# A change to a kernel

A Trainium2 kernel in raw Bass. Each change is traced through the code before it is run; then its result is given, and at the end why.

## The inputs

From the reference program:

~~~python
D_MODEL = 1024
BATCH = 1
SEQ = 256
DEPTH = 2
DEC_BATCH = 1
DEC_SEQ = 256
PAST_LEN = 128
GLA_HEADS = 4
GLA_DK = 64
GLA_DV = 128
GLA_KW = GLA_HEADS * GLA_DK
GLA_WIDTH = GLA_HEADS * GLA_DV
GLA_GATE_RANK = 16
GLA_GATE_TEMP = 16.0
GLA_CHUNK = 64
HY_WIDTH = D_MODEL - GLA_WIDTH
HY_ORDER = 2
HY_DIRS = 2
HY_SHORT = 3
HY_BANDS = 8
HY_EMB = 1 + 2 * HY_BANDS
HY_FFN = 64
HY_N_FILT = HY_ORDER * HY_DIRS * HY_WIDTH
HY_FAST_DECAY = 0.3
HY_SLOW_DECAY = 1.5
HY_DECAY_TARGET = 1e-2
D_FF = -(-8 * D_MODEL // (3 * 256)) * 256
NORM_EPS = 1e-6
IN_SIZES = (GLA_KW, GLA_KW, GLA_WIDTH, GLA_WIDTH, 2 * GLA_GATE_RANK, (HY_ORDER + 1) * HY_WIDTH)
IN_WIDTH = sum(IN_SIZES)
kernel_name = "hybrid_gla_hyena_encoder"
_drawn_inputs = setup_inputs
def setup_inputs(seed: int = 0) -> dict:
    key = jax.random.key(seed)
    keys = jax.random.split(key, 26)
    def nrm(i, shape, scale):
        return scale * jax.random.normal(keys[i], shape, jnp.float32)
    L = DEPTH
    return {
        'x_prompt': nrm(0, (BATCH, SEQ, D_MODEL), 1.0),
        'x_sample': nrm(1, (DEC_BATCH, DEC_SEQ, D_MODEL), 1.0),
        'norm_mix': 1.0 + nrm(2, (L, D_MODEL), 0.02),
        'w_in': nrm(3, (L, D_MODEL, IN_WIDTH), D_MODEL ** -0.5),
        'gla_wg_f': nrm(4, (L, GLA_GATE_RANK, GLA_KW), GLA_GATE_RANK ** -0.5),
        'gla_bg_f': nrm(5, (L, GLA_KW), 0.1),
        'gla_wg_b': nrm(6, (L, GLA_GATE_RANK, GLA_KW), GLA_GATE_RANK ** -0.5),
        'gla_bg_b': nrm(7, (L, GLA_KW), 0.1),
        'gla_norm': 1.0 + nrm(8, (L, GLA_DV), 0.02),
        'hy_conv_w': nrm(9, (L, HY_SHORT, (HY_ORDER + 1) * HY_WIDTH), 0.5),
        'hy_conv_b': nrm(10, (L, (HY_ORDER + 1) * HY_WIDTH), 0.02),
        'hy_w1': nrm(11, (L, HY_EMB, HY_FFN), HY_EMB ** -0.5),
        'hy_b1': nrm(12, (L, HY_FFN), 0.1),
        'hy_freq1': 1.0 + nrm(13, (L, HY_FFN), 0.02),
        'hy_w2': nrm(14, (L, HY_FFN, HY_FFN), HY_FFN ** -0.5),
        'hy_b2': nrm(15, (L, HY_FFN), 0.1),
        'hy_freq2': 1.0 + nrm(16, (L, HY_FFN), 0.02),
        'hy_w3': nrm(17, (L, HY_FFN, HY_N_FILT), 0.01),
        'hy_skip': nrm(18, (L, HY_ORDER, HY_WIDTH), 0.1),
        'hy_norm': 1.0 + nrm(19, (L, HY_WIDTH), 0.02),
        'w_out': nrm(20, (L, D_MODEL, D_MODEL), D_MODEL ** -0.5),
        'norm_ffn': 1.0 + nrm(21, (L, D_MODEL), 0.02),
        'w_gate': nrm(22, (L, D_MODEL, D_FF), D_MODEL ** -0.5),
        'w_up': nrm(23, (L, D_MODEL, D_FF), D_MODEL ** -0.5),
        'w_down': nrm(24, (L, D_FF, D_MODEL), D_FF ** -0.5),
        'norm_final': 1.0 + nrm(25, (D_MODEL,), 0.02),
    }
def setup_inputs(seed=0):
    import zlib
    import numpy as np
    out = dict(_drawn_inputs(seed))
    spreads = {}
    factors = {'gla_bg_f': 3.488,
     'gla_bg_b': 3.5,
     'gla_norm': 5.228,
     'hy_freq1': 3.156,
     'hy_freq2': 2.682,
     'hy_norm': 2.991,
     'norm_ffn': 2.913,
     'norm_final': 2.812}
    for name, (base, spread) in spreads.items():
        noise = np.random.default_rng([zlib.crc32(name.encode()), seed]).standard_normal(out[name].shape)
        drawn = base * np.exp(spread * noise) if base else spread * noise
        out[name] = jnp.asarray(drawn.astype(out[name].dtype))
    for name, factor in factors.items():
        out[name] = (out[name] * factor).astype(out[name].dtype)
    return out
~~~

## The kernel

This version passes the check below. Parts that the changes do not touch are left out, as marked.

~~~python
import math
from contextlib import ExitStack
import numpy as np
import concourse.bass as bass
from concourse import mybir
F32 = mybir.dt.float32
F32R = mybir.dt.float32r
U8 = mybir.dt.uint8
ALU = mybir.AluOpType
ACT = mybir.ActivationFunctionType
P = 128
D_MODEL, SEQ, NSEQ, DEPTH = 1024, 256, 2, 2
TOK = SEQ * NSEQ
HEADS, DK, DV, RANK, TEMP = 4, 64, 128, 16, 16.0
HY, ORDERS = 512, 2
EMB, FFN_HY = 17, 64
D_FF = 2816
EPS = 1e-6
KT = D_MODEL // P
FT = D_FF // P
CT = HY // P
TT = TOK // P
HALF = D_MODEL // 2
U_GLR = 0
U_OUT = 25
U_FFN = U_OUT + KT
U_DOWN = U_FFN + 2 * FT
UNITS = U_DOWN + FT
RING, RAW = 3, 2
KINDS = (("glr", 0), ("q", 0), ("q", 1), ("k", 0), ("k", 1), ("v", 0), ("hv", 0), ("hv", 1), ("hv", 2), ("hv", 3),
         ("v", 1), ("x1", 0), ("x1", 1), ("x1", 2), ("x1", 3), ("v", 2), ("v", 3),
         ("x2", 0), ("x2", 1), ("x2", 2), ("x2", 3), ("r", 0), ("r", 1), ("r", 2), ("r", 3))
BRANCH = {"hv": 0, "x1": CT, "x2": 2 * CT}
EVACS = [sum(k in ("q", "k", "v", "r") for k, _ in KINDS[:t + 1]) for t in range(U_OUT)]
CONVS = [sum(k in BRANCH for k, _ in KINDS[:t + 1]) for t in range(U_OUT)]
GROUP = 3
OUT_BANKS = ((2, 3), (4, 5), (0, 1), (6, 7))
DOWN_BANKS = ((6, 7), (0, 1), (2, 3), (4, 5))
START_BANKS = ((2, 3), (4, 5), (2, 3), (4, 5))
FREE_BANKS = (0, 1, 6, 7)
LEVELS = (128, 64, 32, 16, 8, 4, 2, 1)
MASKED = (16, 8, 4, 2, 1)
STEPS = ((0,), (1, 2, 3), (4, 5), (6, 7))
STEP_OF = (0, 1, 1, 1, 2, 2, 3, 3)
FACT = 6
LA, LC = 2, 4
V_AT = {(6, 0): 0, (11, 1): 1, (16, 0): 2, (17, 0): 3}
T_AT = {(10, 0): 0, (12, 0): 1, (16, 1): 2, (19, 1): 3}
D_AT = {(10, 1): 0, (11, 0): 1, (15, 0): 2, (15, 1): 3, (18, 1): 4, (19, 0): 5, (21, 0): 6, (21, 1): 7}
B_AT = {(13, 0): 0, (14, 1): 1, (17, 1): 2, (18, 0): 3, (20, 0): 4, (20, 1): 5, (22, 1): 6, (23, 0): 7}
C_CW = 0
C_CB = C_CW + 3 * 12
C_GN = C_CB + 12
C_BG = C_GN + 1
C_HN = C_BG + HEADS
# ... lines 56 to 59 left out
C_Z = C_F2 + 1
C_MISC = C_Z + HEADS * P
# ... lines 62 to 64 left out
N_PAR = C_W3 + ORDERS * HY
SKIP_ROW = 64
K_ID = 0
K_FEAT = K_ID + P + P // 2
K_DFT = K_FEAT + SEQ
K_INV = K_DFT + 4 * 2 * P
K_WIN = K_INV + 4 * SEQ
N_CST = K_WIN + 2 * HY
COMPS = 4
F_NET1, F_NET2, F_W3A, F_W3B = 5, 8, 11, 14
class Signal:
    def __init__(self, sem, per_layer):
        self.sem, self.per_layer = sem, per_layer
    def at(self, L, n):
        return L * self.per_layer + n
class Steps:
    def __init__(self, sem):
        self.sem, self.n = sem, 0
    def next(self):
        self.n += 1
        return self.n
def build(nc, x_d, units_d, par_d, cst_d, mask_d, gain_d, y_d):
    with ExitStack() as ctx:
        base = (nc.sbuf_base + 63) // 64 * 64
        place = [base]
        def sb(name, cols, dt=F32, at=None):
            size = cols * (1 if dt == U8 else 4)
            off = at
            if at is None:
                off = place[0]
                place[0] += (size + 31) // 32 * 32
            return nc.alloc_sbuf_tensor_at(name, [P, cols], dt, offset=off)
        def sem(name):
            return ctx.enter_context(nc.semaphore(name))
# ... lines 99 to 106 left out
        par = sb("par", N_PAR)
# ... lines 108 to 116 left out
        prod = sb("prod", 2 * HY, at=xs_at + 8 * HY)[:, :].rearrange("p (r c) -> p r c", r=2)
        sq = sb("sq", 2 * D_MODEL, at=xs_at)[:, :].rearrange("p (s c t) -> p s c t", s=NSEQ, c=CT)
        sg = sb("sg", 2 * TOK, at=xs_at)[:, :].rearrange("p (r t) -> p r t", r=2)
        hid = sb("hid", 2 * TOK, at=xs_at + 8 * TOK)[:, :].rearrange("p (r t) -> p r t", r=2)
# ... lines 121 to 124 left out
        cum_at = place[0]
        cum = sb("cum", HEADS * TOK)[:, :].rearrange("p (h t) -> p h t", h=HEADS)
        bt = sb("bt", HEADS * TOK)[:, :].rearrange("p (h t) -> p h t", h=HEADS)
        ring_at = place[0]
        ring = sb("ring", FACT * TOK)[:, :].rearrange("p (r t) -> p r t", r=FACT)
        amat = sb("amat", 4 * SEQ)[:, :].rearrange("p (k s j i) -> p k s j i", k=2, s=NSEQ, j=2)
        vt_at = place[0]
        v_tok = sb("v_tok", HEADS * TOK)[:, :].rearrange("p (h t c) -> p h t c", h=HEADS, t=TT)
# ... lines 133 to 150 left out
        zlog = u[:, 0:HEADS]
        zneg = v_tok.rearrange("p h t c -> p h (t c)")
        silu_r = kf[:, 0]
        rstd = kf[:, 1, 0]
# ... lines 155 to 159 left out
        mask_f = sb("mask_f", 2 * len(MASKED) * P, at=vt_at)[:, :]
        u_seq = u.rearrange("p c (s t) -> p c s t", s=NSEQ)
        ident = cst[:, K_ID:K_ID + P]
        feat = cst[0:EMB, K_FEAT:K_FEAT + SEQ]
# ... lines 164 to 167 left out
        ps = ctx.enter_context(nc.psum_tensor("ps", [P, 8, TOK], F32))
        def norm_banks(b):
            return START_BANKS if b == 0 else OUT_BANKS if b % 2 else DOWN_BANKS
        s_x = [sem(f"s_x{tt}") for tt in range(TT)]
        s_id, s_win, s_dft, s_inv, s_mask = sem("s_id"), sem("s_win"), sem("s_dft"), sem("s_inv"), sem("s_mask")
# ... lines 173 to 207 left out
        kfc = Signal(sem("s_kfc"), 8)
        zp = Signal(sem("s_zp"), 4)
        zabs = Signal(sem("s_zabs"), 4)
        zln = Signal(sem("s_zln"), 4)
        zmin = Signal(sem("s_zmin"), 4)
        scan = Signal(sem("s_scan"), 4)
        btd = Signal(sem("s_btd"), 4)
        evac = Signal(sem("s_evac"), 12)
        mid = Signal(sem("s_mid"), 12)
# ... lines 217 to 241 left out
        def lvl(h, l):
            return h * len(LEVELS) + l
        def step_at(n):
            return divmod(n, len(STEPS)) if 0 <= n < HEADS * len(STEPS) else None
        def split(t, s):
            return t.rearrange("p (n e s) -> p n e s", e=2, s=s)
        def half(n):
            return slice(HALF * n, HALF * n + HALF)
        def tok(tt):
            return slice(P * tt, P * tt + P)
        block = ctx.enter_context(nc.Block())
        @block.sync
        def _(sp):
            def load_unit(g):
                if g >= RAW:
                    sp.wait_ge(s_lo, g - RAW + 1)
                sp.dma_start(w_raw[:, g % RAW], units_d[g]).then_inc(s_raw[g % RAW], 16)
# ... lines 259 to 287 left out
        def _(act):
            def hi_unit(g):
                if g >= DEPTH * UNITS:
                    return
                act.wait_ge(s_raw[g % RAW], (g // RAW + 1) * 16)
                if g >= RING:
                    act.wait_ge(s_unit, g - RING + 1)
                nc.scalar.activation(w_hi[:, g % RING], w_raw[:, g % RAW], ACT.Copy).then_inc(s_hi, 1)
            def x_square(b, tt):
                for n in range(2):
                    if b == 0:
                        act.wait_ge(s_x[tt], 16)
                        junk = g12[:, D_MODEL * tt + HALF * n:D_MODEL * tt + HALF * n + HALF]
                    else:
                        act.wait_ge(xres.sem, xres.at(b - 1, 2 * tt + n + 1))
                        junk = ps[:, norm_banks(b)[tt][n], :]
                    nc.scalar.activation(junk, x[:, tt, half(n)], ACT.Square,
                                         accum_out=ss[:, 2 * tt + n:2 * tt + n + 1]).then_inc(xsq.sem, 1)
            def x_root(b, tt):
                act.wait_ge(xpre.sem, xpre.at(b, tt + 1))
                act.wait_ge(xsq.sem, xsq.at(b, 2 * tt + 2))
                nc.scalar.activation(rs[:, tt:tt + 1], ss[:, 2 * tt + 1:2 * tt + 2], ACT.Sqrt,
                                     bias=rs[:, TT + tt:TT + tt + 1], scale=1.0 / D_MODEL).then_inc(xrt.sem, 1)
            def x_round(b, tt):
                for n in range(2):
                    act.wait_ge(xt.sem, xt.at(b, 2 * tt + n + 1))
                    nc.scalar.activation(h_hi[:, 4 * n:4 * n + 4, tok(tt)],
                                         ps[:, norm_banks(b)[tt][n], :].rearrange("p (k t) -> p k t", k=4),
                                         ACT.Copy).then_inc(xhi.sem, 1)
            def round_tile(L, n):
                act.wait_ge(normed.sem, normed.at(L, n + 1))
                dst, src = (mg_hi[:, n], silu_r[:, n]) if n < HEADS else (mh_hi[:, n - HEADS], u[:, 8 + n - HEADS])
                nc.scalar.activation(dst, src, ACT.Copy).then_inc(ahi.sem, 1)
            def sine_of(L, n, dst, rows):
                act.wait_ge(turned.sem, turned.at(L, n + 1))
                nc.scalar.activation(dst[0:rows, :], arg[0:rows, :], ACT.Sin).then_inc(sine.sem, 1)
            def filter_copy(L, a, b):
                for n in range(a, b):
                    act.wait_ge(kfp.sem, kfp.at(L, n + 1))
                    nc.scalar.activation(kf[:, n // COMPS, n % COMPS], ps[:, 6 + n % 2, :], ACT.Copy)\
                        .then_inc(kfc.sem, 1)
            def gate_logs(L):
                for h in range(HEADS):
                    act.wait_ge(zp.sem, zp.at(L, h + 1))
                    nc.scalar.activation(zlog[:, h], ps[:, 2 + h, :], ACT.Abs,
                                         bias=par[:, C_BG + h:C_BG + h + 1]).then_inc(zabs.sem, 1)
                for h in range(HEADS):
                    act.wait_ge(zabs.sem, zabs.at(L, h + 1))
                    a = acs.next()
                    nc.scalar.activation(zlog[:, h], zlog[:, h], ACT.Exp, scale=-1.0).then_inc(acs.sem, 1)
                return a
            def gate_logs_end(L, a):
                for h in range(HEADS):
                    act.wait_ge(acs.sem, a - (HEADS - 1 - h))
                    nc.scalar.activation(zlog[:, h], zlog[:, h], ACT.Ln, bias=1.0).then_inc(zln.sem, 1)
            def evacuate(L, t):
                b = ps[:, t % 2, :]
                act.wait_ge(s_unit, L * UNITS + t + 1)
                kind, i = KINDS[t]
                if kind == "glr":
                    nc.scalar.activation(glr_t[:, :], b, ACT.Copy).then_inc(glrt.sem, 1)
                elif kind in ("q", "k"):
                    scale, fwd, bwd = (DK ** -0.5, g2, g1) if kind == "q" else (1.0, g1, g2)
                    for n in range(2):
                        h = 2 * i + n
                        rows = slice(DK * n, DK * n + DK)
                        nc.scalar.activation(fwd[0:DK, h], b[rows], ACT.Copy, scale=scale)
                        last = nc.scalar.activation(bwd[DK:P, h], b[rows], ACT.Copy, scale=scale)
                    last.then_inc(evac.sem, 1)
                elif kind == "v":
                    nc.scalar.activation(u[:, 8 + i], b, ACT.Copy).then_inc(evac.sem, 1)
                elif kind == "r":
                    if i == 0:
                        act.wait_ge(prd.sem, prd.at(L, 4))
                    nc.scalar.activation(silu_r[:, i], b, ACT.Silu).then_inc(evac.sem, 1)
                else:
                    c = BRANCH[kind] + i
                    if kind == "x2":
                        act.wait_ge(vtp.sem, vtp.at(L, HEADS))
                    nc.scalar.activation(u[:, c], b, ACT.Identity, bias=par[:, C_CB + c:C_CB + c + 1],
                                         scale=par[:, C_CW + 12 + c:C_CW + 13 + c]).then_inc(mid.sem, 1)
            def factors(L, slot):
                hp = step_at(slot - 4)
                if hp:
                    for l in STEPS[hp[1]]:
                        n = lvl(hp[0], l)
                        act.wait_ge(expo.sem, expo.at(L, n + 1))
                        nc.scalar.activation(ring[:, n % FACT], ring[:, n % FACT], ACT.Exp,
                                             scale=1.0 / TEMP).then_inc(fact.sem, 1)
            def cross_level(L, h):
                act.wait_ge(pair.sem, pair.at(L, 4 * h + 1))
                if h:
                    act.wait_ge(op_.sem, op_.at(L, h))
                nc.scalar.activation(amat[:, 1, :, 0], ps[:, LC, 0:SEQ].rearrange("p (s i) -> p s i", s=NSEQ), ACT.Copy)
                nc.scalar.activation(amat[:, 1, :, 1], ps[:, LC + 1, 0:SEQ].rearrange("p (s i) -> p s i", s=NSEQ),
                                     ACT.Copy).then_inc(cross.sem, 1)
            def big_levels(L, h):
                act.wait_ge(pair.sem, pair.at(L, 4 * h + 2))
                a = acs.next()
                nc.scalar.activation(amat[:, 0].rearrange("p s j i -> p (s j i)"), ps[:, LA, :], ACT.Copy)\
                    .then_inc(acs.sem, 1)
                act.wait_ge(acs.sem, a)
                bw = ps[:, LA + 1, :].rearrange("p (s j i) -> p s j i", s=NSEQ, j=2)
                for rows, cols in ((slice(64, P), slice(0, 64)), (slice(32, 64), slice(0, 32)),
                                   (slice(96, P), slice(64, 96))):
                    last = nc.scalar.activation(amat[rows, 0, :, :, cols], bw[rows, :, :, cols], ACT.Copy)
                last.then_inc(big.sem, 1)
            def v_copy(L, h):
                act.wait_ge(vtp.sem, vtp.at(L, h + 1))
                if h == 0:
                    act.wait_ge(scan.sem, scan.at(L, HEADS))
                nc.scalar.activation(v_tok[:, h].rearrange("p t c -> p (t c)"), ps[:, 6 + h % 2, :],
                                     ACT.Copy).then_inc(vtc.sem, 1)
            def o_copy(L, h):
                act.wait_ge(op_.sem, op_.at(L, h + 1))
                nc.scalar.activation(v_tok[:, h].rearrange("p t c -> p (t c)"), ps[:, LA, :], ACT.Copy)\
                    .then_inc(oc.sem, 1)
                nc.scalar.activation(ps[:, LA, :], ps[:, LA, :], ACT.Square).then_inc(osq.sem, 1)
            def turn_copy(L, i):
                for t in range(2):
                    act.wait_ge(utp.sem, utp.at(L, 2 * i + t + 1))
                    nc.scalar.activation(u_tok[:, t], ps[:, 6 + t, :], ACT.Copy).then_inc(utc.sem, 1)
            def hyena_square(L, s):
                if s == 0:
                    act.wait_ge(gated.sem, gated.at(L, 6))
                    act.wait_ge(ufp.sem, ufp.at(L, 8))
                else:
                    act.wait_ge(gated.sem, gated.at(L, 8))
                    act.wait_ge(yfd.sem, yfd.at(L, 8))
                nc.scalar.activation(sq[:, s], u[:, 8:12, SEQ * s:SEQ * s + SEQ], ACT.Square).then_inc(sqd.sem, 1)
# ... lines 418 to 436 left out
            filter_copy(0, 7, 8)
            x_round(0, 3)
            hi_unit(1)
            for L in range(DEPTH):
                for slot in range(U_OUT):
                    factors(L, slot)
                    hi_unit(L * UNITS + slot + 2)
                    if (slot - 1, 1) in V_AT:
                        v_copy(L, V_AT[slot - 1, 1])
                    if (slot - 1, 1) in T_AT:
                        turn_copy(L, T_AT[slot - 1, 1])
                    for h in range(HEADS):
                        if slot == 4 * h + 5:
                            cross_level(L, h)
                        if slot == 4 * h + 6:
                            big_levels(L, h)
                        if slot == 4 * h + 9:
                            o_copy(L, h)
                    if slot == 21:
                        act.wait_ge(o_ms.sem, o_ms.at(L, 1))
                        nc.scalar.activation(oss[:, :], oss[:, :], ACT.Sqrt).then_inc(o_rms.sem, 1)
                    if slot == 22:
                        hyena_square(L, 0)
                    if slot == 24:
                        hyena_square(L, 1)
                        round_tile(L, 0)
                        round_tile(L, 1)
                    if (slot, 0) in V_AT:
                        v_copy(L, V_AT[slot, 0])
                    if (slot, 0) in T_AT:
                        turn_copy(L, T_AT[slot, 0])
                    if slot == 1:
                        a = gate_logs(L)
                    evacuate(L, slot)
                    if L and slot < 3:
                        filter_copy(L, (3, 5, 7)[slot], (5, 7, 8)[slot])
                    if slot == 1:
                        gate_logs_end(L, a)
                round_tile(L, 2)
                round_tile(L, 3)
                hi_unit(L * UNITS + U_OUT + 2)
                hi_unit(L * UNITS + U_OUT + 3)
                act.wait_ge(hy_inv.sem, hy_inv.at(L, 1))
                nc.scalar.activation(rstd, rstd, ACT.Sqrt).then_inc(hy_rms.sem, 1)
                round_tile(L, 4)
                round_tile(L, 5)
                hi_unit(L * UNITS + U_OUT + 4)
                round_tile(L, 6)
                round_tile(L, 7)
                for k in range(5, KT):
                    hi_unit(L * UNITS + U_OUT + k)
                b, nxt = 2 * L + 1, L * UNITS + U_FFN
                x_square(b, 0)
                x_root(b, 0)
                x_square(b, 1)
                x_root(b, 1)
                x_round(b, 0)
                x_square(b, 2)
                x_root(b, 2)
                x_round(b, 1)
                x_square(b, 3)
                x_root(b, 3)
                hi_unit(nxt)
                x_round(b, 2)
                x_round(b, 3)
                hi_unit(nxt + 1)
                for f in range(FT):
                    g = L * UNITS + U_FFN + 2 * f
                    hi_unit(g + 2)
                    act.wait_ge(s_unit, g + 1)
# ... lines 507 to 510 left out
                    act.wait_ge(hidn.sem, hidn.at(L, f + 1))
                    nc.scalar.activation(hid_hi[:, f], hid[:, f % 2], ACT.Copy).then_inc(hhi.sem, 1)
                    if L + 1 < DEPTH:
                        if f == F_NET1 + 1:
# ... lines 515 to 543 left out
        def _(pool):
            def lo_unit(g):
                if g >= DEPTH * UNITS:
                    return
                pool.wait_ge(s_hi, g + 1)
                nc.gpsimd.tensor_tensor(w_lo[:, g % RING], w_raw[:, g % RAW], w_hi[:, g % RING].bitcast(F32),
                                        ALU.subtract).then_inc(s_lo, 1)
            def rest_tile(L, n):
                pool.wait_ge(ahi.sem, ahi.at(L, n + 1))
                if n < HEADS:
                    lo, src, hi = mg_lo[:, n], silu_r[:, n], mg_hi[:, n]
                else:
                    lo, src, hi = mh_lo[:, n - HEADS], u[:, 8 + n - HEADS], mh_hi[:, n - HEADS]
                nc.gpsimd.tensor_tensor(lo, src, hi.bitcast(F32), ALU.subtract).then_inc(alo.sem, 1)
            def exponents(L, slot):
                hp = step_at(slot - 3)
                if not hp:
                    return
                h, p = hp
                if p == 0:
                    pool.wait_ge(btd.sem, btd.at(L, h + 1))
                for l in STEPS[p]:
                    s, n = LEVELS[l], lvl(h, l)
# ... lines 567 to 569 left out
                    elif l == 4:
                        pool.wait_ge(zp.sem, zp.at(L, HEADS))
                    d, b = split(ring[:, n % FACT], s), split(bt[:, h], s)
                    m = cum[:, h, s - 1:TOK:2 * s].unsqueeze(2).to_broadcast([P, TOK // (2 * s), s])
                    nc.gpsimd.tensor_tensor(d[:, :, 0], m, b[:, :, 0], ALU.subtract)
                    nc.gpsimd.tensor_tensor(d[:, :, 1], b[:, :, 1], m, ALU.subtract).then_inc(expo.sem, 1)
            def sums(L, n):
                pool.wait_ge(prd.sem, prd.at(L, n + 1))
                d = n % 2
                re, im = spec[:, 2 * d], spec[:, 2 * d + 1]
                nc.gpsimd.tensor_tensor(re, re, prod[:, 0], ALU.subtract)
                nc.gpsimd.tensor_tensor(im, im, prod[:, 1], ALU.add).then_inc(yfd.sem, 1)
            nc.gpsimd.memset(ones[:, :], 1.0).then_inc(s_ones, 1)
            lo_unit(0)
# ... lines 584 to 613 left out
        def _(v):
            def x_add(b, tt):
                for n in range(2):
                    if n == 0:
                        v.wait_ge(outp.sem, outp.at(b - 1, tt + 1))
                    nc.vector.tensor_tensor(x[:, tt, half(n)], x[:, tt, half(n)], ps[:, norm_banks(b)[tt][n], :],
                                            ALU.add).then_inc(xres.sem, 1)
            def x_mean(b, tt):
                v.wait_ge(xsq.sem, xsq.at(b, 2 * tt + 1))
                nc.vector.tensor_scalar(rs[:, TT + tt:TT + tt + 1], ss[:, 2 * tt:2 * tt + 1], 1.0 / D_MODEL, EPS,
                                        ALU.mult, ALU.add).then_inc(xpre.sem, 1)
            def x_scale(b, tt):
                v.wait_ge(xrt.sem, xrt.at(b, tt + 1))
# ... lines 627 to 639 left out
            def x_rest(b, tt, n):
                v.wait_ge(xhi.sem, xhi.at(b, 2 * tt + n + 1))
                nc.vector.tensor_tensor(h_lo[:, 4 * n:4 * n + 4, tok(tt)],
                                        ps[:, norm_banks(b)[tt][n], :].rearrange("p (k t) -> p k t", k=4),
                                        h_hi[:, 4 * n:4 * n + 4, tok(tt)].bitcast(F32),
                                        ALU.subtract).then_inc(xlo.sem, 1)
# ... lines 646 to 662 left out
            def reduce_turn(L, n, rows, bank, b, f):
# ... lines 664 to 667 left out
                    v.wait_ge(sine.sem, sine.at(L, n))
                a = dve.next()
                nc.vector.tensor_scalar(t, ps[0:rows, bank, 0:SEQ], par[0:rows, b:b + 1], par[0:rows, f:f + 1],
                                        ALU.add, ALU.mult).then_inc(dve.sem, 1)
                v.wait_ge(dve.sem, a)
                magic = 1.5 * 2.0 ** 23
                a = dve.next()
                nc.vector.tensor_scalar(k, t, 1.0 / (2 * math.pi), magic, ALU.mult, ALU.add).then_inc(dve.sem, 1)
                v.wait_ge(dve.sem, a)
                a = dve.next()
                nc.vector.tensor_scalar(k, k, -magic, None, ALU.add).then_inc(dve.sem, 1)
                v.wait_ge(dve.sem, a)
                for c in TURN_PARTS:
                    a = dve.next()
                    nc.vector.scalar_tensor_tensor(out=t, in0=k, scalar=-c, in1=t, op0=ALU.mult,
                                                   op1=ALU.add).then_inc(dve.sem, 1)
                    v.wait_ge(dve.sem, a)
                nc.vector.tensor_scalar(t, t, PI_BELOW, -PI_BELOW, ALU.min, ALU.max).then_inc(turned.sem, 1)
            def hidden_pair(L):
                v.wait_ge(sine.sem, sine.at(L, 2))
                nc.vector.tensor_copy(hid_b[L][0:FFN_HY, :], hid_a[L][0:FFN_HY, :])
                a = dve.next()
                nc.vector.tensor_scalar(hid_b[L][FFN_HY:P, :], hid_a[L][FFN_HY:P, :], -1.0, None, ALU.mult)\
                    .then_inc(dve.sem, 1)
                v.wait_ge(dve.sem, a)
                nc.vector.memset(hid_a[L][FFN_HY:P, 0:1], 0.0).then_inc(hidab.sem, 1)
            def window(L, o):
                for n in range(4):
                    t, k = divmod(n, 2)
                    v.wait_ge(abp.sem, abp.at(L, 4 * o + n + 1))
                    nc.vector.tensor_tensor(ab[o][:, t, k], ps[:, FREE_BANKS[n], :], win[:, t], ALU.mult)\
                        .then_inc(abw.sem, 1)
            def gate_sums(L, h):
                v.wait_ge(zabs.sem, zabs.at(L, h + 1))
                nc.vector.tensor_scalar(zneg[:, h], ps[:, 2 + h, :], par[:, C_BG + h:C_BG + h + 1], 0.0,
                                        ALU.add, ALU.min).then_inc(zmin.sem, 1)
                v.wait_ge(zln.sem, zln.at(L, h + 1))
                v.wait_ge(zmin.sem, zmin.at(L, h + 1))
                for s in range(NSEQ):
                    cols = slice(SEQ * s, SEQ * s + SEQ)
                    last = nc.vector.tensor_tensor_scan(cum[:, h, cols], zneg[:, h, cols], zlog[:, h, cols],
                                                        0.0, ALU.add, ALU.subtract)
                last.then_inc(scan.sem, 1)
                v.wait_ge(scan.sem, scan.at(L, h + 1))
                b, c = (t[:, h].rearrange("p (s t) -> p s t", s=NSEQ) for t in (bt, cum))
                nc.vector.tensor_copy(b[0:DK], c[0:DK])
                nc.vector.tensor_copy(b[DK:P, :, 1:SEQ], c[DK:P, :, 0:SEQ - 1]).then_inc(btd.sem, 1)
            def scaled(L, slot):
                hp = step_at(slot - 4)
                if not hp:
                    return
                h, p = hp
                if p == 0:
                    v.wait_ge(evac.sem, evac.at(L, EVACS[3 + h // 2]))
                for l in STEPS[p]:
                    s, n = LEVELS[l], lvl(h, l)
                    v.wait_ge(fact.sem, fact.at(L, n + 1))
                    f = split(ring[:, n % FACT], s)
                    nc.vector.tensor_tensor(f[:, :, 0], split(g1[:, h], s)[:, :, 0], f[:, :, 0], ALU.mult)
                    nc.vector.tensor_tensor(f[:, :, 1], split(g2[:, h], s)[:, :, 1], f[:, :, 1], ALU.mult)\
                        .then_inc(xld.sem, 1)
            def put_levels(L, slot):
                hp = step_at(slot - 5)
                if not hp or hp[1] == 0:
                    return
                h, p = hp
                v.wait_ge(pair.sem, pair.at(L, 4 * h + p + 1))
                if p == 1:
                    v.wait_ge(big.sem, big.at(L, h + 1))
                done = 10 * h + (0, 0, 2, 6)[p]
                for l in (3,) if p == 1 else STEPS[p]:
                    for way in range(2):
                        if done:
                            v.wait_ge(put.sem, put.at(L, done))
                        nc.vector.copy_predicated(
                            amat[:, 0].rearrange("p s j i -> p (s j) i"),
                            mask[:, l - 3, way].unsqueeze(1).to_broadcast([P, 4, P]),
                            ps[:, (LC if l % 2 else LA) + way, :].rearrange("p (n c) -> p n c", n=4))\
                            .then_inc(put.sem, 1)
                        done += 1
            def short_conv(L, t):
                kind, i = KINDS[t]
                if kind not in BRANCH:
                    return
                c = BRANCH[kind] + i
                b = ps[:, t % 2, :].rearrange("p (s t) -> p s t", s=NSEQ)
                v.wait_ge(mid.sem, mid.at(L, CONVS[t]))
                a = dve.next()
                nc.vector.scalar_tensor_tensor(out=u_seq[:, c, :, 1:SEQ], in0=b[:, :, 0:SEQ - 1],
                                               scalar=par[:, C_CW + c:C_CW + c + 1], in1=u_seq[:, c, :, 1:SEQ],
                                               op0=ALU.mult, op1=ALU.add).then_inc(dve.sem, 1)
                v.wait_ge(dve.sem, a)
                nc.vector.scalar_tensor_tensor(out=u_seq[:, c, :, 0:SEQ - 1], in0=b[:, :, 1:SEQ],
                                               scalar=par[:, C_CW + 24 + c:C_CW + 25 + c],
                                               in1=u_seq[:, c, :, 0:SEQ - 1],
                                               op0=ALU.mult, op1=ALU.add).then_inc(conv.sem, 1)
            def products(L, n):
                o, d = n // 4, n % 2
                ur, ui = ps[:, 6, :], ps[:, 7, :]
                kr, ki = kf[:, o, 2 * d], kf[:, o, 2 * d + 1]
                v.wait_ge(ufp.sem, ufp.at(L, n + 1))
                if n:
                    v.wait_ge(yfd.sem, yfd.at(L, n))
                nc.vector.tensor_tensor(spec[:, 2 * d], ur, kr, ALU.mult)
                nc.vector.tensor_tensor(prod[:, 0], ui, ki, ALU.mult)
                nc.vector.tensor_tensor(prod[:, 1], ur, ki, ALU.mult)
                nc.vector.tensor_tensor(spec[:, 2 * d + 1], ui, kr, ALU.mult).then_inc(prd.sem, 1)
            def gating(L, n):
                o, s, b = n // 4, n // 2 % 2, n % 2
                v.wait_ge(conv.sem, conv.at(L, CONVS[KINDS.index((("x1", "x2")[o], 2 * b + 1))]))
                v.wait_ge(invp.sem, invp.at(L, n + 1))
                z = u[:, 4 * (o + 1) + 2 * b:4 * (o + 1) + 2 * b + 2, SEQ * s:SEQ * s + SEQ]
                nc.vector.tensor_tensor(z, ps[:, 6 + b, :].rearrange("p (c t) -> p c t", c=2), z, ALU.mult)\
                    .then_inc(gated.sem, 1)
            def o_sum(L, h):
                v.wait_ge(osq.sem, osq.at(L, h + 1))
                nc.vector.tensor_reduce(oss[:, TT * h:TT * h + TT], ps[:, LA, :].rearrange("p (t c) -> p t c", t=TT),
                                        mybir.AxisListType.X, ALU.add).then_inc(osum.sem, 1)
            def o_gate(L, h):
                v.wait_ge(otp.sem, otp.at(L, h + 1))
                v.wait_ge(evac.sem, evac.at(L, EVACS[U_OUT - HEADS + h]))
                nc.vector.scalar_tensor_tensor(out=silu_r[:, h], in0=ps[:, 2 + h, :], scalar=par[:, C_GN:C_GN + 1],
                                               in1=silu_r[:, h], op0=ALU.mult, op1=ALU.mult).then_inc(normed.sem, 1)
            v.wait_ge(s_id, 16)
            v.wait_ge(s_par, 16)
            reduce_turn(0, 0, FFN_HY, 0, C_B1, C_F1)
            reduce_turn(0, 1, P, 1, C_B2, C_F2)
            hidden_pair(0)
            v.wait_ge(s_win, 16)
            window(0, 0)
            window(0, 1)
            norm(0)
            v.wait_ge(s_mask, 16)
            nc.vector.tensor_copy(mask.rearrange("p l d c -> p (l d c)"), mask_f).then_inc(s_pre0, 1)
            v.wait_ge(s_pre0, 1)
            for L in range(DEPTH):
                for slot in range(U_OUT):
                    if (slot - 1, 1) in D_AT:
                        products(L, D_AT[slot - 1, 1])
                    if slot:
                        short_conv(L, slot - 1)
                    if (slot - 1, 1) in B_AT:
                        gating(L, B_AT[slot - 1, 1])
                    scaled(L, slot)
                    put_levels(L, slot)
                    if slot == 2:
                        nc.vector.memset(bt.rearrange("p h (s t) -> p (h s) t", s=NSEQ)[DK:P, :, 0:1], 0.0)
                        for h in range(HEADS):
                            gate_sums(L, h)
                    for h in range(HEADS):
                        if slot == 4 * h + 9:
                            o_sum(L, h)
                    if slot == 21:
                        v.wait_ge(osum.sem, osum.at(L, HEADS))
                        nc.vector.tensor_scalar(oss[:, :], oss[:, :], 1.0 / DV, EPS, ALU.mult, ALU.add)\
                            .then_inc(o_ms.sem, 1)
                    if slot == 22:
                        v.wait_ge(o_rms.sem, o_rms.at(L, 1))
                        a = dve.next()
                        nc.vector.reciprocal(oss[:, :], oss[:, :]).then_inc(dve.sem, 1)
                        v.wait_ge(dve.sem, a)
                        for h in range(HEADS):
                            nc.vector.tensor_tensor(
                                v_tok[:, h], v_tok[:, h],
                                oss[:, TT * h:TT * h + TT].unsqueeze(2).to_broadcast([P, TT, DV]),
                                ALU.mult).then_inc(osc.sem, 1)
                    if slot == 24:
                        o_gate(L, 0)
                        o_gate(L, 1)
                        o_gate(L, 2)
                    if (slot, 0) in D_AT:
                        products(L, D_AT[slot, 0])
                    if (slot, 0) in B_AT:
                        gating(L, B_AT[slot, 0])
                o_gate(L, 3)
                v.wait_ge(stat.sem, stat.at(L, 2))
                nc.vector.tensor_scalar(rstd, ps[:, 6, :], 1.0 / HY, EPS, ALU.mult, ALU.add).then_inc(hy_ms.sem, 1)
                v.wait_ge(hy_ms.sem, hy_ms.at(L, 1))
                nc.vector.reciprocal(rstd, rstd).then_inc(hy_inv.sem, 1)
# ... lines 847 to 873 left out
        def _(pe):
            def passes(bank, g, k, act_hi, act_lo, start, stop):
                out = ps[:, bank, :]
                hi, lo = w_hi[:, g % RING, P * k:P * k + P], w_lo[:, g % RING, P * k:P * k + P]
                nc.tensor.matmul(out, hi, act_hi, start=start, stop=False)
                nc.tensor.matmul(out, hi, act_lo, start=False, stop=False)
                return nc.tensor.matmul(out, lo, act_hi, start=False, stop=stop)
            def rows(banks, g, act_hi, act_lo, start, stop):
                for n in range(2):
                    nc.tensor.matmul(ps[:, banks[n], :], act_hi, w_hi[:, g % RING, half(n)], start=start, stop=False)
                    nc.tensor.matmul(ps[:, banks[n], :], act_hi, w_lo[:, g % RING, half(n)], start=False, stop=False)
                for n in range(2):
                    last = nc.tensor.matmul(ps[:, banks[n], :], act_lo, w_hi[:, g % RING, half(n)], start=False,
                                            stop=stop)
                return last
            def x_turn(b, tt, release=False):
                for k in range(KT):
                    if k % 4 == 0:
                        pe.wait_ge(xsd.sem, xsd.at(b, 2 * tt + k // 4 + 1))
                        if b == 0 and tt >= 2:
                            pe.wait_ge(xlo.sem, xlo.at(b, 2 * (tt - 2) + k // 4 + 1))
                    t = nc.tensor.transpose(ps[:, norm_banks(b)[tt][k // 4], P * (k % 4):P * (k % 4) + P],
                                            xs[:, tt % 2, P * k:P * k + P], ident)
                    if k % 4 == 3:
                        t.then_inc(xt.sem, 1)
                    elif k == 0 and release:
                        t.then_inc(s_unit, 1)
            def net_one(L):
                pe.wait_ge(s_par, 16 * (L + 1))
                nc.tensor.matmul(ps[0:FFN_HY, 0, 0:SEQ], par[0:EMB, C_W1:C_W1 + FFN_HY], feat, start=True,
                                 stop=True).then_inc(net.sem, 1)
            def net_two(L):
                pe.wait_ge(sine.sem, sine.at(L, 1))
                nc.tensor.matmul(ps[:, 1, 0:SEQ], par[0:FFN_HY, C_W2:C_W2 + P], hid1[0:FFN_HY, :],
                                 start=True, stop=True).then_inc(net.sem, 1)
# ... lines 909 to 915 left out
                    elif n == 0:
                        pe.wait_ge(hidab.sem, hidab.at(L, 1))
                    h = (hid_a[L], hid_b[L])[k][:, t * P:(t + 1) * P]
                    last = nc.tensor.matmul(ps[:, FREE_BANKS[n], :], h, w3, start=True, stop=n != 0)
                    if n == 0:
                        last = nc.tensor.matmul(ps[:, FREE_BANKS[0], :], skip_sel, skip, start=False, stop=True)
                    last.then_inc(abp.sem, 1)
            def filter_spectra(L, a, b):
                for n in range(a, b):
                    if n == 0:
                        pe.wait_ge(s_dft, 16)
                        pe.wait_ge(abw.sem, abw.at(L, 8))
                    if n < 2:
                        if L:
                            pe.wait_ge(xlo.sem, xlo.at(2 * L, n + 1))
                    else:
                        pe.wait_ge(kfc.sem, kfc.at(L, n - 1))
                    for t in range(2):
                        last = nc.tensor.matmul(ps[:, 6 + n % 2, :], dft[:, n % COMPS, t], ab[n // COMPS][:, t, n % 2],
                                                start=t == 0, stop=t == 1)
                    last.then_inc(kfp.sem, 1)
            def low_rank_gates(L):
                for h in range(HEADS):
                    if h == 0:
                        pe.wait_ge(glrt.sem, glrt.at(L, 1))
                    nc.tensor.matmul(ps[:, 2 + h, :], par[:, C_Z + P * h:C_Z + P * h + P], glr_t[:, :],
                                     start=True, stop=True).then_inc(zp.sem, 1)
            def level_step(L, h, p):
                pe.wait_ge(xld.sem, xld.at(L, lvl(h, STEPS[p][-1]) + 1))
                ways = [slice(DK * way, DK * way + DK) for way in range(2)]
                if p == 0:
                    if h == 0:
                        pe.wait_ge(scan.sem, scan.at(L, HEADS))
                    else:
                        pe.wait_ge(put.sem, put.at(L, 10 * h))
                    xl = ring[:, lvl(h, 0) % FACT]
                    for q in range(NSEQ):
                        low, up = slice(SEQ * q, SEQ * q + P), slice(SEQ * q + P, SEQ * q + SEQ)
                        for way, rows in enumerate(ways):
                            j, i = (low, up) if way == 0 else (up, low)
                            last = nc.tensor.matmul(ps[:, LC + way, P * q:P * q + P], xl[rows, j], xl[rows, i],
                                                    start=True, stop=True)
                    last.then_inc(pair.sem, 1)
                    return
                if p == 1:
                    if h:
                        pe.wait_ge(osum.sem, osum.at(L, h))
                    for n in range(TT):
                        nc.tensor.matmul(ps[:, LA, P * n:P * n + P], g1[:, h, tok(n)], g2[:, h, tok(n)],
                                         start=True, stop=True)
                    for l in (1, 2):
                        s, xl = LEVELS[l], ring[:, lvl(h, l) % FACT]
                        for q in range(NSEQ):
                            for n in range(SEQ // (2 * s)):
                                low, up = 2 * s * n, 2 * s * n + s
                                for way, rows in enumerate(ways):
                                    j, i = (low, up) if way == 0 else (up, low)
                                    col = SEQ * q + P * (j // P) + i % P
                                    nc.tensor.matmul(ps[j % P:j % P + s, LA + way, col:col + s],
                                                     xl[rows, SEQ * q + j:SEQ * q + j + s],
                                                     xl[rows, SEQ * q + i:SEQ * q + i + s], start=True, stop=True)
                    pe.wait_ge(cross.sem, cross.at(L, h + 1))
                else:
                    pe.wait_ge(put.sem, put.at(L, 10 * h + (0, 0, 2, 6)[p]))
                    pe.wait_ge(big.sem, big.at(L, h + 1))
# ... lines 981 to 987 left out
            def turn_v(L, h):
                t = KINDS.index(("v", h))
                pe.wait_ge(evac.sem, evac.at(L, EVACS[t]))
                if h == 0:
                    pe.wait_ge(kfc.sem, kfc.at(L, 8))
                if h in (1, 2):
                    pe.wait_ge(prd.sem, prd.at(L, 2 * h))
                if h == 3:
                    pe.wait_ge(utc.sem, utc.at(L, 6))
                for n in range(TT):
                    last = nc.tensor.transpose(ps[:, 6 + h % 2, P * n:P * n + P], u[:, 8 + h, tok(n)], ident)
                last.then_inc(vtp.sem, 1)
            def attend(L, h):
                pe.wait_ge(put.sem, put.at(L, 10 * h + 10))
                pe.wait_ge(cross.sem, cross.at(L, h + 1))
                pe.wait_ge(vtc.sem, vtc.at(L, h + 1))
                for s in range(NSEQ):
                    for i in range(2):
                        for j in range(2):
                            last = nc.tensor.matmul(ps[:, LA, P * (2 * s + i):P * (2 * s + i) + P],
                                                    amat[:, int(i != j), s, j], v_tok[:, h, 2 * s + j],
                                                    start=j == 0, stop=j == 1)
                last.then_inc(op_.sem, 1)
            def turn_o(L, h):
                pe.wait_ge(osc.sem, osc.at(L, h + 1))
                for n in range(TT):
                    last = nc.tensor.transpose(ps[:, 2 + h, P * n:P * n + P], v_tok[:, h, n], ident)
                last.then_inc(otp.sem, 1)
# ... lines 1016 to 1056 left out
            def sum_square(L, s):
                pe.wait_ge(sqd.sem, sqd.at(L, s + 1))
                pe.wait_ge(gated.sem, gated.at(L, 7))
                for c in range(CT):
                    last = nc.tensor.matmul(ps[:, 6, SEQ * s:SEQ * s + SEQ], ones[:, :], sq[:, s, c],
                                            start=c == 0, stop=c == CT - 1)
                last.then_inc(stat.sem, 1)
# ... lines 1064 to 1220 left out
TURN_PARTS = (6.28125, 0.0019350051879882812, 3.019916050561733e-07)
PI_BELOW = 3.1415925
def constants():
    t = np.arange(SEQ)
    n = 2 * SEQ
    def angle(f):
        return np.pi * ((t[:, None] * (2 * f[None, :] + 1)) % (2 * n)) / n
    f = np.arange(P)
    dft = np.stack([np.cos(angle(f)), -np.sin(angle(f)), np.cos(angle(f + P)), -np.sin(angle(f + P))])
# ... lines 1230 to 1244 left out
    for l, s in enumerate(MASKED):
        same = j // (2 * s) == i // (2 * s)
        masks[:, l, 0] = same & (j // s % 2 == 0) & (i // s % 2 == 1)
        masks[:, l, 1] = same & (j // s % 2 == 1) & (i // s % 2 == 0)
    return cst, masks.reshape(P, -1)
def columns(v):
    return v.reshape(-1, P).T
def pack_units(a, L):
    def tiles(w):
        return w.reshape(KT, P, -1, P).transpose(2, 1, 0, 3).reshape(-1, P, KT * P)
    w_in = a["w_in"][L]
    first = {"q": 0, "k": 256, "v": 512, "r": 1024, "hv": 1568, "x1": 2080, "x2": 2592}
    cols = [np.tile(w_in[:, 1536:1568], (1, 4)) if kind == "glr" else w_in[:, first[kind] + P * i:first[kind] + P * i + P]
            for kind, i in KINDS]
    gate, up = tiles(a["w_gate"][L]), tiles(a["w_up"][L])
    return np.concatenate([
        tiles(np.concatenate(cols, axis=1)), a["w_out"][L].reshape(KT, P, D_MODEL),
        np.stack([gate, up], axis=1).reshape(-1, P, KT * P), a["w_down"][L].reshape(FT, P, D_MODEL),
    ])
def pack_par(a, L):
    par = np.zeros((P, N_PAR), np.float32)
# ... lines 1266 to 1269 left out
    for h in range(HEADS):
        k = slice(DK * h, DK * h + DK)
        par[0:DK, C_BG + h] = a["gla_bg_f"][L][k]
        par[DK:P, C_BG + h] = a["gla_bg_b"][L][k]
        par[0:RANK, C_Z + P * h:C_Z + P * h + DK] = a["gla_wg_f"][L][:, k]
        par[RANK:2 * RANK, C_Z + P * h + DK:C_Z + P * h + P] = a["gla_wg_b"][L][:, k]
    par[:, C_HN:C_B1] = columns(a["hy_norm"][L])
    par[0:FFN_HY, C_B1] = a["hy_b1"][L]
# ... lines 1278 to 1280 left out
        par[rows, C_B2] = a["hy_b2"][L]
        par[rows, C_F2] = a["hy_freq2"][L]
# ... lines 1283 to 1285 left out
    par[SKIP_ROW, C_MISC:C_W3] = a["hy_skip"][L].reshape(-1)
    return par
def kernel(**inputs):
    import concourse.bacc as bacc
# ... lines 1290 to 1303 left out
    args = [nc.dram_tensor(n, v.shape, mybir.dt.from_np(v.dtype), kind="ExternalInput").ap()
            for n, v in arrays.items()]
    y = nc.dram_tensor("out_y", (TT, P, D_MODEL), F32, kind="ExternalOutput").ap()
    build(nc, *args, y)
    r = run_bass_kernel_spmd(nc, [arrays], core_ids=[0])
    y = r.results[0]["out_y"].reshape(NSEQ, 1, SEQ, D_MODEL)
    return np.ascontiguousarray(y[0]), np.ascontiguousarray(y[1])
~~~

## The check

Each version is built for the chip and then run in the instruction-level simulator with its race detector on. The run must end, and the outputs must be finite and agree with the reference within bounds. A version can fail by a data race, a semaphore race, a deadlock, NaN or inf, wrong values, a read of memory that it has not written, or a refusal by the build. The simulator fills memory that was never written with NaN and refuses most reads of bytes that still belong to an earlier tile.

## Change 1, to the kernel above

~~~diff
--- before.py
+++ after.py
@@ -335,11 +335,14 @@
                     act.wait_ge(zabs.sem, zabs.at(L, h + 1))
                     a = acs.next()
                     nc.scalar.activation(zlog[:, h], zlog[:, h], ACT.Exp, scale=-1.0).then_inc(acs.sem, 1)
-                return a
-            def gate_logs_end(L, a):
                 for h in range(HEADS):
                     act.wait_ge(acs.sem, a - (HEADS - 1 - h))
                     nc.scalar.activation(zlog[:, h], zlog[:, h], ACT.Ln, bias=1.0).then_inc(zln.sem, 1)
+            def shift_sums(L, h):
+                act.wait_ge(scan.sem, scan.at(L, h + 1))
+                b, c = (t[:, h].rearrange("p (s t) -> p s t", s=NSEQ) for t in (bt, cum))
+                nc.scalar.activation(b[0:DK], c[0:DK], ACT.Copy)
+                nc.scalar.activation(b[DK:P, :, 1:SEQ], c[DK:P, :, 0:SEQ - 1], ACT.Copy).then_inc(btd.sem, 1)
             def evacuate(L, t):
                 b = ps[:, t % 2, :]
                 act.wait_ge(s_unit, L * UNITS + t + 1)
@@ -466,12 +469,14 @@
                     if (slot, 0) in T_AT:
                         turn_copy(L, T_AT[slot, 0])
                     if slot == 1:
-                        a = gate_logs(L)
+                        gate_logs(L)
+                    if slot in (2, 3):
+                        shift_sums(L, 2 * (slot - 2))
                     evacuate(L, slot)
+                    if slot in (2, 3):
+                        shift_sums(L, 2 * (slot - 2) + 1)
                     if L and slot < 3:
                         filter_copy(L, (3, 5, 7)[slot], (5, 7, 8)[slot])
-                    if slot == 1:
-                        gate_logs_end(L, a)
                 round_tile(L, 2)
                 round_tile(L, 3)
                 hi_unit(L * UNITS + U_OUT + 2)
@@ -697,10 +702,13 @@
                     v.wait_ge(abp.sem, abp.at(L, 4 * o + n + 1))
                     nc.vector.tensor_tensor(ab[o][:, t, k], ps[:, FREE_BANKS[n], :], win[:, t], ALU.mult)\
                         .then_inc(abw.sem, 1)
+            def gate_parts(L):
+                for h in range(HEADS):
+                    v.wait_ge(zp.sem, zp.at(L, h + 1))
+                    nc.vector.tensor_scalar(zneg[:, h], ps[:, 2 + h, :], par[:, C_BG + h:C_BG + h + 1], 0.0,
+                                            ALU.add, ALU.min).then_inc(zmin.sem, 1)
+                nc.vector.memset(bt.rearrange("p h (s t) -> p (h s) t", s=NSEQ)[DK:P, :, 0:1], 0.0)
             def gate_sums(L, h):
-                v.wait_ge(zabs.sem, zabs.at(L, h + 1))
-                nc.vector.tensor_scalar(zneg[:, h], ps[:, 2 + h, :], par[:, C_BG + h:C_BG + h + 1], 0.0,
-                                        ALU.add, ALU.min).then_inc(zmin.sem, 1)
                 v.wait_ge(zln.sem, zln.at(L, h + 1))
                 v.wait_ge(zmin.sem, zmin.at(L, h + 1))
                 for s in range(NSEQ):
@@ -708,10 +716,6 @@
                     last = nc.vector.tensor_tensor_scan(cum[:, h, cols], zneg[:, h, cols], zlog[:, h, cols],
                                                         0.0, ALU.add, ALU.subtract)
                 last.then_inc(scan.sem, 1)
-                v.wait_ge(scan.sem, scan.at(L, h + 1))
-                b, c = (t[:, h].rearrange("p (s t) -> p s t", s=NSEQ) for t in (bt, cum))
-                nc.vector.tensor_copy(b[0:DK], c[0:DK])
-                nc.vector.tensor_copy(b[DK:P, :, 1:SEQ], c[DK:P, :, 0:SEQ - 1]).then_inc(btd.sem, 1)
             def scaled(L, slot):
                 hp = step_at(slot - 4)
                 if not hp:
@@ -810,8 +814,9 @@
                         gating(L, B_AT[slot - 1, 1])
                     scaled(L, slot)
                     put_levels(L, slot)
+                    if slot == 1:
+                        gate_parts(L)
                     if slot == 2:
-                        nc.vector.memset(bt.rearrange("p h (s t) -> p (h s) t", s=NSEQ)[DK:P, :, 0:1], 0.0)
                         for h in range(HEADS):
                             gate_sums(L, h)
                     for h in range(HEADS):
@@ -945,7 +950,8 @@
                 ways = [slice(DK * way, DK * way + DK) for way in range(2)]
                 if p == 0:
                     if h == 0:
-                        pe.wait_ge(scan.sem, scan.at(L, HEADS))
+                        pe.wait_ge(zabs.sem, zabs.at(L, HEADS))
+                        pe.wait_ge(zmin.sem, zmin.at(L, HEADS))
                     else:
                         pe.wait_ge(put.sem, put.at(L, 10 * h))
                     xl = ring[:, lvl(h, 0) % FACT]
~~~

### Trace

1. Hunks, in order.
 - `gate_logs`: absorbs the four Ln activations, touching `zlog`, `acs`, `zln`.
 - New ACT `shift_sums`: reads `cum`, writes `bt`, waits `scan`, increments `btd`.
 - ACT slot loop: `gate_logs` in slot 1. Heads 0 and 1 are shifted around `evacuate(L, 2)`, heads 2 and 3 around `evacuate(L, 3)`.
 - New DVE `gate_parts`: waits `zp`, reads banks 2..5, writes `zneg`, increments `zmin`, then memsets the first `bt` columns.
 - `gate_sums`: loses the `zabs` wait, the min operation and the two copies.
 - DVE loop: `gate_parts` in slot 1, scans still in slot 2.
 - PE `level_step`: for p=0, h=0 the `scan` wait becomes `zabs` and `zmin`, each at HEADS.

2. Does the Ln block still count correctly? Each layer takes four `acs.next()` values. In layer 0 they are a-3, a-2, a-1 and a; Ln for head 0 waits a-3, and Ln for head 3 waits a. Each head's Exp increment therefore comes before its Ln. `zln` reaches 4 in layer 0 and 8 in layer 1, matching `Signal(..., 4)`. The function is now self-contained, and no printed caller of the removed `gate_logs_end` remains.

3. Can ACT and DVE block each other? ACT in slot 2 waits `scan >= 1` before evacuating unit 2. DVE reaches that scan after `gate_parts`, which waits only for `zp` 1..4. It then waits for `zln` 1, already issued by ACT in slot 1. DVE's slot 1 and 2 conv calls concern units 0 and 1, kinds glr and q, so `short_conv` returns. `scaled` and `put_levels` start later, and `products` starts at slot 10. DVE therefore needs nothing from ACT's slot 2. In slot 3 ACT waits for scans 3 and 4, all issued in DVE slot 2. The printed waits contain no cycle. Part of the PE loop is left out, but `gate_logs` already waited for `zp` at this same place.

4. `btd` for Pool: exponents for head 0 start at slot 3 and wait for `btd` 1; head 1 starts at slot 7, head 3 at slot 15. ACT emits increments 1, 2, 3, 4 in head order, so the values match. The lower-half Copy carries no increment, but the upper-half Copy follows it on ACT's strict FIFO and carries it. Does the increment cover column 0? `shift_sums` writes upper columns 1..255 of each sequence; column 0 comes from the memset, placed before every scan on the DVE queue. The chain is memset, later scan with `scan`, ACT wait, `btd`, Pool. Operands are SBUF to SBUF, 64 partitions, with the same start partition on both sides and fp32 throughout: legal for ACT.

5. Is the scan result ready for the copy? `act.wait_ge(scan.sem, scan.at(L, h + 1))` waits for the second sequence's scan of head h. The first sequence's scan is earlier on DVE. The shifted copy reads 0..254 and writes 1..255 within each sequence, as the removed DVE copy did. Values are unchanged.

6. Does the earlier memset hit live `bt` bytes? It formerly stood in slot 2 with no printed wait inside slots 0..2. Now it follows four `zp` waits, so it has more ordering than before. Aliases in lines 133 to 150 are left out.

7. `zneg` lies on `v_tok`, which `mask_f` also covers. In layer 0 the mask copy precedes it on DVE, with `v.wait_ge(s_pre0, 1)` closing that read. Losing `zabs` also loses an order after ACT. What remains is `zp`, which follows PE's `glrt` wait, hence ACT's slot 0 glr copy. Between that and Abs the printed ACT work writes `w_hi` and `kf`, or reads banks 6 and 7. Nothing printed touches `v_tok` there. On the later side, `v_copy` head 0 waits `scan` at HEADS, so `zneg` is not overwritten early.

8. What did PE's removed `scan` wait protect? Banks 4 and 5 are rewritten by `level_step` p=0. Their readers are Abs and min for heads 2 and 3, now covered by `zabs` 4 and `zmin` 4. `zlog` is `u[:, 0:4]`, overwritten by ACT's hv evacuation from slot 6; ACT itself has waited for scan 4 in slot 3. That part is closed.

9. The remaining place is the banks' two readers. ACT runs
`act.wait_ge(zp.sem, zp.at(L, h + 1))` and then Abs from `ps[:, 2 + h, :]`.
DVE now runs `v.wait_ge(zp.sem, zp.at(L, h + 1))` and then `tensor_scalar` from `ps[:, 2 + h, :]`.
Is there any other order between them? For head 0 both are released by `zp` = 1. ACT waits for nothing from DVE before Abs. DVE waits for nothing from ACT after `zp`, because `zabs` is gone from this path and the `zln` wait stands later, in `gate_sums`. Head 3 has the same form: bank 5, `zp` = 4 on both sides; layer 1 repeats it with values 5..8.

10. Do two reads matter? Both cover 128 partitions and 512 fp32 columns, a whole 2 KiB bank in all four quadrants. The Trainium skill's page "PSUM — Partial Sum Buffer" says that a ScalarE read together with a VectorE read in one bank and quadrant raises `PSUM_COLLISION` and can return wrong data; the hardware neither stalls nor arbitrates. The old `v.wait_ge(zabs.sem, zabs.at(L, h + 1))` kept them apart, although min does not use Abs's result. The new PE waits order only the later writer of banks 4 and 5, not these readers. The conflict stays open.

11. Weighing: shapes, counters, the `bt` handover and progress all hold. The one open fault is the unordered ACT and DVE access to PSUM banks 2..5, first possible at bank 2 in layer 0, slot 1. Both readers are released by the same increment, so overlap is likely unless ACT lags. Values would match if the simulator treated the reads as harmless; that is the main doubt. The forecast is a PSUM bank conflict reported as a data race.

Verdict before the run: it fails with a data race (chance of passing: 23 in 100).

### Result

The version failed with a data race.

~~~text
PsumBankConflict: PSUM bank conflict (core 0): Activation READ(ps) and the earlier DVE READ(ps) both use PSUM bank 2, partitions 0-31, and nothing orders them: the earlier instruction is DVE instruction #51 and engine Activation is only synchronized with DVE instructions through #49.
Prior Instruction I-2976 : DVE TensorScalarPtr wait:S[s_zp]>=1 out=[dt.float32@v_tok_74_set:[[2048, 128], [1, 512]]] in=[dt.float32@ps_set+1024:[[4096, 128], [1, 512]], dt.float32@par_57_set+49:[[2621, 128], [1, 1]], 0] op0=AluOpType.add reverse0=False op1=AluOpType.min reverse1=False apply_transpose=False is_tensor_scalar_addr=False is_scalar_tensor_tensor=False is_tensor_tensor_scan=False negate_second_output=False  update:S[s_zmin]++1
Current Instruction I-600 : ACT Activation wait:S[s_zp]>=1 out=[dt.float32@u_76_set:[[6144, 128], [1, 512]]] in=[dt.float32@ps_set+1024:[[4096, 128], [1, 512]], dt.float32@par_57_set+49:[[2621, 128], [1, 1]], 1, 0] func=ActivationFunctionType.Abs  update:S[s_zabs]++1
~~~

## Trying a fix

Steps 9 and 10 found this fault. The message's DVE TensorScalarPtr on `v_tok`, bank 2, is the head 0 min in `gate_parts`; the ACT Activation is its Abs. Both wait for `s_zp` >= 1. DVE instruction #51 is the min, and ACT knows DVE only through #49.

~~~diff
--- before.py
+++ after.py
@@ -705,5 +705,5 @@
             def gate_parts(L):
                 for h in range(HEADS):
-                    v.wait_ge(zp.sem, zp.at(L, h + 1))
+                    v.wait_ge(zabs.sem, zabs.at(L, h + 1))
                     nc.vector.tensor_scalar(zneg[:, h], ps[:, 2 + h, :], par[:, C_BG + h:C_BG + h + 1], 0.0,
                                             ALU.add, ALU.min).then_inc(zmin.sem, 1)
~~~

Each min now starts after the Abs that read the same bank, and `zabs` implies the `zp` count that Abs waited for, so banks 2 to 5 are each read in turn. All four Abs are issued in ACT's slot 1 without needing this DVE work, so no cycle arises, and counts stay at four per layer. The remaining risk is a hidden race from ACT writing `bt`, whose possible aliases lie in left-out lines; it looks small. Chance of passing: 89 in 100.

The patched version passed the check.

The run confirms that the `zabs` wait clears the reported bank conflict and that no other fault shows in the simulator; the patched version was not run on a chip. The patch cures the fault. Each head's min now has to wait for that head's Abs, while the moves to `gate_parts` and `shift_sums` stay. It leaves PE's `zabs` wait redundant, since `zmin` at HEADS now implies it. The forecast's small risk for `bt` was a guess at left-out lines.

## Why change 1 failed

The deciding rule is in the Trainium skill's page "PSUM — Partial Sum Buffer": two engines may not access one bank and quadrant together, two reads included. Before the change, `v.wait_ge(zabs.sem, zabs.at(L, h + 1))` in `gate_sums` held each min until that head's Abs was done.

A chip would be harmed where the reads overlap: the page reports `PSUM_COLLISION`, status 1004 and wrong read data. This kernel on a chip: not run.

The trace in hindsight. Step 9 decided it: one `zp` increment releases both readers. Step 10 supplied the rule.

Three side claims are false. Step 2, "Each layer takes four `acs.next()` values": `gate_logs` takes four and `big_levels` takes another four, so the printed code shows eight per layer. The a-3 to a arithmetic still holds, since the four Exp values are consecutive. Step 3, "`products` starts at slot 10": key (10, 1) is tested as `(slot - 1, 1)`, so the first call runs at slot 11. Step 10, that PE's new waits order "only the later writer of banks 4 and 5": they count all four heads and stand before `level_step` p=1 on PE, which writes banks 2 and 3, so they order that writer too. They still do not order the two readers.

The doubt in step 11, that the check might treat the reads as harmless, is settled. Steps 3, 6 and 7 lean partly on left-out lines. The patched version keeps the moves that steps 3 and 6 weigh and passes, in the simulator only; it restores the `zabs` wait, so its run does not test what step 7 says about losing that wait.

To carry over. When a wait between two engines' accesses to PSUM is removed or replaced, check whether the two are still ordered wherever they use the same bank and quadrant, even if both are reads and neither result depends on the other.
